# A change to a kernel

A Trainium2 kernel in raw Bass. Each change is traced through the code before it is run; then its result is given, and at the end why.

## The inputs

From the reference program:

~~~python
D_MODEL = 1024
BATCH = 1
SEQ = 256
DEPTH = 2
GRID_W = 64
CTX_LEN = 256
HEAD_DIM = 64
A_HEADS = 8
A_KV_HEADS = 2
A_WINDOW = 128
A_BLOCK = 128
B_HEADS = 8
NA_ROWS = 8
NA_COLS = 16
QA_W = A_HEADS * HEAD_DIM
KVA_W = A_KV_HEADS * HEAD_DIM
QKVB_W = B_HEADS * HEAD_DIM
EVEN_SPLITS = (QA_W, QA_W + KVA_W, QA_W + 2 * KVA_W, QA_W + 2 * KVA_W + QKVB_W, QA_W + 2 * KVA_W + 2 * QKVB_W)
EVEN_IN = QA_W + 2 * KVA_W + 3 * QKVB_W
EVEN_OUT = (A_HEADS + B_HEADS) * HEAD_DIM
C_HEADS = 16
C_Q_RANK = 384
C_KV_RANK = 256
C_NOPE = 64
C_ROPE = 32
C_V = 64
C_IN = C_Q_RANK + C_KV_RANK + C_ROPE
C_OUT = C_HEADS * C_V
Q_BLOCK = 128
D_FF = 4 * D_MODEL
N_EVEN = (DEPTH + 1) // 2
N_ODD = DEPTH // 2
ROPE_THETA = 10000.0
NORM_EPS = 1e-6
NEG_INF = -1e30
DEPTH_2 = 1
EPS = 1e-6
DN_HEADS = 4
DN_DK = 128
DN_DV = 128
DN_KEY = DN_HEADS * DN_DK
DN_VAL = DN_HEADS * DN_DV
DN_CONV = 3
CHUNK = 64
SC_WIDTH = 512
SC_CONV = 3
FN_GROUPS = 4
FN_GROUP_DIM = 128
N_BRANCH = 3
def setup_inputs(seed=0):
    out = dict(first_inputs(seed))
    for name, value in second_inputs(seed + 1).items():
        if name != "x":
            out[name + "_2"] = value
    return out
def setup_inputs(seed=0):
    import zlib
    import numpy as np
    out = dict(_drawn_inputs(seed))
    spreads = {}
    factors = {'norm_mix': 6.616,
     'a_q_norm': 8.0,
     'a_k_norm': 8.0,
     'a_sink': 8.0,
     'b_q_norm': 8.0,
     'b_k_norm': 8.0,
     'b_rpb': 8.0,
     'o_qa_norm': 8.0,
     'o_kva_norm': 6.375,
     'o_qn_nope': 8.0,
     'o_qn_rope': 8.0,
     'o_kn_nope': 8.0,
     'o_kn_rope': 8.0,
     'ctx_2': 52.552,
     'c_ctx_2': 64.0,
     'b_mod_2': 4.518,
     'norm1_g_2': 8.0,
     'dn_a_log_2': 3.57,
     'dn_dt_bias_2': 2.796,
     'dn_onorm_g_2': 200.0,
     'b_gate_2': 22.071,
     'norm2_g_2': 64.0,
     'final_g_2': 28.005,
     'w_fn_out_2': 5.574}
    for name, (base, spread) in spreads.items():
        noise = np.random.default_rng([zlib.crc32(name.encode()), seed]).standard_normal(out[name].shape)
        drawn = base * np.exp(spread * noise) if base else spread * noise
        out[name] = jnp.asarray(drawn.astype(out[name].dtype))
    for name, factor in factors.items():
        out[name] = (out[name] * factor).astype(out[name].dtype)
    return out
~~~

## The kernel

This version passes the check below. Parts that the changes do not touch are left out, as marked.

~~~python
from contextlib import ExitStack
import numpy as np
import concourse.bass as bass
from concourse import mybir
F32 = mybir.dt.float32
F32R = mybir.dt.float32r
ALU = mybir.AluOpType
ACT = mybir.ActivationFunctionType
AX = mybir.AxisListType
P = 128
D = 1024
DC = D // P
LAT = 256
TOK = 512
# ... lines 15 to 17 left out
GRID = 64
HD = 64
# ... lines 20 to 26 left out
SIDES = 2
EPS = 1e-6
MASKED = -1e30
# ... lines 30 to 36 stand in the diff
        out[name] = slice(at, at + n)
        at += n
    return out, at
PARAMS, N_PARAMS = columns(
    [("cond0", 16), ("cond2", 16), ("ada_b0", 96), ("ada_b1", 96), ("ada_b2", 96),
     ("norms0", 32), ("norms1", 32), ("norms2", 32),
     ("gain_even", 13), ("sink", 8),
# ... lines 44 to 50 stand in the diff
                    ("between", P * len(LEVELS)), ("within", P * len(LEVELS)),
# ... lines 52 to 59 left out
    for part, pos in enumerate((t // GRID, t % GRID)):
# ... lines 61 to 68 left out
def const_arrays():
    i, j = np.arange(P)[:, None], np.arange(P)[None, :]
    shared = np.zeros((P, N_SHARED), np.float32)
# ... lines 72 to 78 stand in the diff
    c0[:, C0["cos"]], c0[:, C0["sin"]] = np.tile(cos, (2, 1)), np.tile(sin, (2, 1))
    c0[:, C0["rot"]] = np.kron(np.eye(2), swap).T
    scale = HD ** 0.5
    q, k = np.arange(LAT)[:, None], np.arange(LAT)[None, :]
    window = np.where(np.abs(q - k) <= 128, 0.0, MASKED * scale)
    first = np.clip(q % GRID - 8, 0, GRID - 16)
    near = np.where((k % GRID >= first) & (k % GRID < first + 16), 0.0, MASKED * scale)
    for name, m in (("window", window), ("near", near)):
        c0[:, C0[name]] = m.reshape(2, P, LAT).transpose(1, 0, 2).reshape(P, 2 * LAT)
    c1 = np.zeros((P, N_C1), np.float32)
# ... lines 89 to 113 left out
WEIGHTS = {
# ... lines 115 to 124 left out
def build(nc, dram, out):
    with ExitStack() as ctx:
        def sb(name, *shape):
            return ctx.enter_context(nc.sbuf_tensor(name, [P, *shape], F32))
        sems = {}
        def sem(name):
            if name not in sems:
                sems[name] = ctx.enter_context(nc.semaphore(name))
            return sems[name]
# ... lines 134 to 138 left out
        ring = [sb(f"weights{r}", SLOT) for r in range(RING)]
        params = sb("params", N_PARAMS)
        shared = sb("shared", N_SHARED)
# ... lines 142 to 160 stand in the diff
            return consts[:, c0_at + s.start:c0_at + s.stop]
# ... lines 162 to 182 left out
        near = take(8, 2 * LAT)
# ... lines 184 to 197 left out
        def split_tensor(name, *shape, at=None):
# ... lines 199 to 208 left out
        w_hi = split_tensor("w_hi", PARTS, PART, P, at=parts_at)
        w_lo = split_tensor("w_lo", PARTS, PART, P, at=parts_at + PARTS * PART * P)
# ... lines 211 to 214 left out
        HID = {}
# ... lines 216 to 261 left out
        groups = {}
        opened = [0]
        closed = [0, 0]
        stream = []
        parts = []
        weights_in = [sem(f"weights_in{r}") for r in range(RING)]
        def filled(eng, tag):
            b, _, n = groups[tag]
            eng.wait_ge(psum_filled[b], n + 1)
        def drained(eng, tag):
            b, n, _ = groups[tag]
            eng.wait_ge(psum_drained[b], n + 1)
        def bank(tag):
            return banks[groups[tag][0]]
        def free(tag):
            return psum_drained[groups[tag][0]]
        def columns512(a):
            return a.rearrange("p a b -> p (a b)").rearrange("p (k c) -> p k c", c=512)
# ... lines 280 to 311 left out
        ATT = {
# ... lines 313 to 324 stand in the diff
        def q_items():
            return [dict(tag=("uq", i), rows=slice(0, MLA_QK), w=LAT, mat=k1("mean96")[0:MLA_QK, :], scale=1.0,
# ... lines 327 to 336 left out
        ROPE = {
# ... lines 338 to 349 left out
        def _(pe):
            mm = nc.tensor.matmul
            def open_group(tag, which=None):
                if which is None:
                    g = opened[0]
# ... lines 355 to 361 stand in the diff
                    groups[tag] = (b, n, closed[which % 2])
                if n:
# ... lines 364 to 371 stand in the diff
                stream.append([name, blk, None])
                pe.wait_ge(weights_in[n % RING], 16 * (n // RING + 1))
                rows, cols, _ = WEIGHTS[name]
                kc = rows // P
                return ring[n % RING][:, 0:kc * cols].rearrange("p (k c) -> p k c", c=cols)
            def release_block(tag):
                stream[-1][2] = tag
            def product(tag, kc, lhsT, rhs, rows=slice(0, P), width=TOK, before=None):
                b = open_group(tag)
                for k in range(kc):
                    if before:
                        before(k)
                    last = mm(b[rows, 0:width], lhsT(k), rhs(k), start=k == 0, stop=k == kc - 1)
                close(last, tag)
            def linear(name, act, width, before=None, tag=None, blocks=None, only=None):
                rows, cols, nb = WEIGHTS[name]
# ... lines 388 to 396 left out
            def split_linear(name, blocks, hi, lo, width, tag, before=None):
# ... lines 398 to 400 left out
                for blk in blocks:
                    stream.append([name, blk, None])
                    for mi in range(cols // P):
                        t = tag(m)
                        b = open_group(t)
                        for k0 in range(0, kc, PART):
# ... lines 407 to 409 left out
                            pe.wait_ge(sem("w_hi_ready"), q + 1)
                            pe.wait_ge(sem("w_lo_ready"), q + 1)
                            for k in range(k0, k0 + n):
# ... lines 413 to 417 left out
                                last = mm(b[:, 0:width], wl, hi(k), start=False, stop=k == kc - 1)
                            if k0 + n < kc:
                                used[0] += 1
                                last.then_inc(sem("part_used"), 1)
                                parts[-1][3] = used[0]
                        parts[-1][3] = t
                        close(last, t)
# ... lines 425 to 487 stand in the diff
                for c in range(DC):
                    pe.wait_ge(sem(f"{name}_sq"), c + 1)
                    ins = mm(b[:, 0:width], ones, sq[:, c % 2, 0:width], start=c == 0, stop=c == DC - 1)
                    if c < DC - 1:
                        ins.then_inc(sem(f"{name}_used"), 1)
                close(ins, t)
# ... lines 494 to 500 left out
            def rope(name, i):
                acts, rows, swap, _, _, _, src = ROPE[name]
# ... lines 503 to 506 left out
            def attention(name):
# ... lines 508 to 510 left out
                for i in range(n + lag + 1):
                    if i < n:
                        u = units[i]
                        t = (name, "s", i)
                        b = open_group(t)
                        ins = mm(b[:, 0:u["n"]], u["q"], u["k"], start=True, stop=u["bias"] is None)
# ... lines 517 to 524 stand in the diff
                        t = (name, "t", j)
# ... lines 526 to 531 left out
                    if i > lag:
# ... lines 533 to 538 left out
                        for kt, v in enumerate(u["v"]):
                            ins = mm(b[u["rows"], u["cols"]], v, a["probT"][j % 3][:, kt * P:(kt + 1) * P],
# ... lines 541 to 547 stand in the diff
                hi, lo = HID[f"mlp{n}"]
# ... lines 549 to 554 left out
                def down(q):
                    split_linear(f"mlp_down{n}", [2 * q, 2 * q + 1], lambda k: hi[:, (8 * q + k) % keep, :],
                                 lambda k: lo[:, (8 * q + k) % keep, :], width, lambda m: (f"mlp_down{n}", 8 * q + m),
# ... lines 558 to 569 stand in the diff
                for mi in range(4):
                    i = blk * 4 + mi
# ... lines 572 to 592 left out
            pe.wait_ge(sem("near_ready"), 1)
# ... lines 594 to 596 left out
            attention("even")
# ... lines 598 to 607 stand in the diff
                product(("cq", i), DC, lambda k: w[:, k, i * P:(i + 1) * P], lambda k: h[:, k, 0:LAT], width=LAT,
                        before=h_ready("mix1") if i == 0 else None)
            product(("ckv", 0), DC, lambda k: w[:, k, 384:512], lambda k: h[:, k, :])
            release_block(("ckv", 0))
            w = take_block("odd_in_b", 0)
# ... lines 613 to 619 stand in the diff
                    if i < n - 1:
# ... lines 621 to 661 left out
            attention("odd")
# ... lines 663 to 672 stand in the diff
                product(("ba", t), DC, lambda k: h[:, k, t * P:(t + 1) * P], lambda k: w[:, k, :], width=16,
# ... lines 674 to 758 left out
            for s in range(4):
# ... lines 760 to 774 left out
                for d in range(2):
# ... lines 776 to 780 left out
                        heads(("S", d, s), lambda hd: KD[d][:, hs(hd)], lambda hd: VN[d][:, hs(hd)])
# ... lines 782 to 788 stand in the diff
                for hd in range(DN_HEADS):
                    ins = nc.tensor.transpose(b[:, hs(hd)], otok[:, t, hs(hd)], ident)
# ... lines 791 to 797 left out
            linear("fn_out", lambda k: fnT[:, k, :], LAT, lambda k: drained(pe, ("f2", k)))
# ... lines 799 to 806 stand in the diff
                         lambda m: ("ffn_out", m), lambda k, m: pe.wait_ge(sem("ffn_hid"), k + 1) if m == 0 else None)
            norm("final", LAT)
        def part_free(eng, q):
            if q >= PARTS:
                end = parts[q - PARTS][3]
                if isinstance(end, tuple):
# ... lines 813 to 821 stand in the diff
        def split_part(w, q):
            return w[:, q % PARTS, 0:parts[q][2] // P, :]
# ... lines 824 to 839 left out
        def _(sp):
            def load(dst, src, s):
                sp.dma_start(dst, src).then_inc(sem(s), 16)
            load(params[:, :], dram["params"], "consts_in")
            for n, (name, blk, tag) in enumerate(stream):
                if n >= RING:
# ... lines 846 to 851 stand in the diff
                size = rows // P * cols
                load(ring[n % RING][:, 0:size], dram[name][blk], f"weights_in{n % RING}")
        @block.scalar
        def _(act):
            A = nc.scalar.activation
# ... lines 857 to 873 stand in the diff
                    if c >= 2:
                        act.wait_ge(sem(f"{name}_used"), c - 1)
                    A(sq[:, c % 2, 0:width], x[:, c, 0:width], ACT.Square).then_inc(sem(f"{name}_sq"), 1)
                t = (name, "ss")
# ... lines 878 to 884 stand in the diff
                    for s in range(width // LAT):
                        act.wait_ge(sem(f"{name}_m"), c * (width // LAT) + s + 1)
# ... lines 887 to 901 stand in the diff
# ... lines 902 to 905 left out
            def item_root(name, i):
# ... lines 907 to 911 left out
                A(root[it["rows"], i % 2, 0:it["w"]], bank(t)[it["rows"], 0:it["w"]], ACT.Sqrt,
                  bias=eps[it["rows"], :]).then_inc(free(t), 1)
# ... lines 914 to 916 left out
            split = [0]
            def split_until(end):
                while split[0] < end:
                    q = split[0]
                    split[0] += 1
                    n = parts[q][0]
                    act.wait_ge(weights_in[n % RING], 16 * (n // RING + 1))
                    part_free(act, q)
                    A(split_part(w_hi, q), raw_part(q), ACT.Copy).then_inc(sem("w_hi_ready"), 1)
# ... lines 926 to 932 left out
            def mlp(name, width, func, end):
# ... lines 934 to 941 left out
                for step, i in mlp_groups(name):
# ... lines 943 to 950 left out
                    ins.then_inc(free(tag) if name == "ffn" else sem(f"{name}_relu"), 1)
# ... lines 952 to 958 left out
            def attention(name):
                a = ATT[name]
# ... lines 961 to 970 stand in the diff
# ... lines 971 to 973 left out
                        A(a["prob"][i % 4][:, 0:u["n"]], bank(t)[:, 0:u["n"]], ACT.Exp, bias=stat[:, 1, i:i + 1],
                          scale=a["scale"], accum_out=stat[:, 2, i:i + 1]).then_inc(free(t), 1)
# ... lines 976 to 983 stand in the diff
                        filled(act, t)
                        if j >= 3:
# ... lines 986 to 998 stand in the diff
# ... lines 999 to 1004 left out
# ... lines 1005 to 1011 stand in the diff
            filled(act, ("cq", 2))
            act.dma_start(x[:, :, LAT:TOK], dram["ctx2"]).then_inc(sem("ctx2_in"), 16)
            for name, n, width, rank in (("cq", 3, LAT, Q_RANK), ("ckv", 2, TOK, KV_RANK)):
                for i in range(n):
# ... lines 1016 to 1020 left out
                    A(sq[:, i % 2, 0:width], bank((name, i))[:, 0:width], ACT.Square).then_inc(sem(f"{name}_sq"), 1)
# ... lines 1022 to 1048 left out
            attention("odd")
# ... lines 1050 to 1056 stand in the diff
                drained(e, ("mlp_down1", 24 + c))
# ... lines 1058 to 1060 left out
            A(beta, gsum[:, :, 0:8], ACT.Sigmoid).then_inc(sem("gate_parts"), 1)
            A(dtmp[:, 1], dtmp[:, 1], ACT.Exp, scale=-1.0).then_inc(sem("act_chain"), 1)
            A(decay[:, 0:8], par("a_log"), ACT.Exp).then_inc(sem("gate_parts"), 1)
            act.wait_ge(sem("act_chain"), 1)
            A(dtmp[:, 2], dtmp[:, 1], ACT.Ln, bias=1.0).then_inc(sem("gate_parts"), 1)
# ... lines 1066 to 1130 left out
            for s in range(4):
                for d in range(2):
                    if s:
                        filled(act, ("o2" if SCAN[d][s - 1] < 2 else "S", d, s - 1))
                    else:
# ... lines 1136 to 1143 stand in the diff
            for i in range(24):
                split_until(min(parts_before("gate"), PART_END[("gate", i)] + PARTS))
                filled(act, ("gate", i))
                A(gates[:, i, :], bank(("gate", i))[:, 0:LAT], ACT.Sigmoid, bias=par("b_gate")[:, i:i + 1])\
                    .then_inc(free(("gate", i)), 1)
            for i in range(5):
                if i < 4:
# ... lines 1151 to 1153 left out
                    A(sq[:, i % 2, 0:LAT], onT[:, i, :], ACT.Square).then_inc(sem("on_sq"), 1)
# ... lines 1155 to 1164 left out
            norm("final", LAT, lambda e, c: drained(e, ("ffn_out", c)), None)
# ... lines 1166 to 1170 left out
        def _(dve):
            V = nc.vector
            count = [0]
            def link(ins):
# ... lines 1175 to 1193 stand in the diff
                                            in1=g[:, 8 * at:8 * at + 8, :], op0=ALU.add, op1=ALU.mult))
            def norm(name, width, n, at):
                drained(dve, (name, "ss"))
                link(V.reciprocal(root[:, 0, 0:width], root[:, 0, 0:width]))
                for c in range(DC):
                    for s in range(width // LAT):
                        cols = slice(s * LAT, (s + 1) * LAT)
                        V.scalar_tensor_tensor(out=h[:, c, cols], in0=x[:, c, cols],
                                               scalar=gains[n][:, at + c, s:s + 1], in1=root[:, 0, cols],
                                               op0=ALU.mult, op1=ALU.mult).then_inc(sem(f"{name}_m"), 1)
# ... lines 1204 to 1225 left out
            def rope(name, i):
                acts, rows, _, cos, sin, tmp, src = ROPE[name]
# ... lines 1228 to 1231 left out
                V.tensor_tensor(tmp[rows, i % 2, :], bank(t)[rows, 0:LAT], sin[rows, :], ALU.mult)\
                    .then_inc(free(t), 1)
            def attention(name):
                a = ATT[name]
                units, n = a["units"], len(a["units"])
# ... lines 1237 to 1245 stand in the diff
                        filled(dve, t)
# ... lines 1247 to 1249 left out
                        else:
# ... lines 1251 to 1258 stand in the diff
                        drained(dve, (name, "s", j))
                        if u["sink"] is not None:
                            sinks[0] += 1
                            dve.wait_ge(sem("sink_exp"), sinks[0])
                            link(V.tensor_tensor(stat[:, 2, j:j + 1], stat[:, 2, j:j + 1], stat[:, 3, j:j + 1], ALU.add))
# ... lines 1264 to 1271 stand in the diff
                        V.tensor_copy(h[:, c, 0:a["width"]], bank((name, "o", c))[:, 0:a["width"]])\
                            .then_inc(free((name, "o", c)), 1)
            split = [0]
            def split_until(end):
                while split[0] < end:
                    q = split[0]
                    split[0] += 1
                    dve.wait_ge(sem("w_hi_ready"), q + 1)
                    part_free(dve, q)
                    V.tensor_tensor(split_part(w_lo, q), raw_part(q), split_part(w_hi, q).bitcast(F32), ALU.subtract)\
                        .then_inc(sem("w_lo_ready"), 1)
# ... lines 1283 to 1306 left out
            def mlp(name, width, end, n):
# ... lines 1308 to 1314 left out
                for step, i in mlp_groups(name):
# ... lines 1316 to 1331 left out
                    else:
# ... lines 1333 to 1335 left out
                        for s in range(width // LAT):
                            cols = slice(s * LAT, (s + 1) * LAT)
                            ins = V.scalar_tensor_tensor(out=x[:, i % 8, cols], in0=bank(t)[:, cols],
                                                         scalar=mod[n][:, 40 + i % 8, s:s + 1], in1=x[:, i % 8, cols],
# ... lines 1340 to 1375 stand in the diff
            for at, (name, n, width, dst) in enumerate((("cq", 3, LAT, cq), ("ckv", 2, TOK, ckv))):
                drained(dve, (name, "ss"))
                link(V.reciprocal(root[:, at, 0:width], root[:, at, 0:width]))
                for i in range(n):
# ... lines 1380 to 1383 left out
                    V.engine_nop().then_inc(free(t), 1)
                    V.engine_nop().then_inc(sem(f"{name}_scaled"), 1)
# ... lines 1386 to 1392 left out
            for i in range(8):
# ... lines 1394 to 1396 left out
                    rope("uq", 13 + i)
# ... lines 1398 to 1409 stand in the diff
            norm("mix2", TOK, 2, 0)
            for t in range(4):
                filled(dve, ("ba", t))
                V.tensor_copy(gsum[:, t, :], bank(("ba", t))[:, 0:16]).then_inc(free(("ba", t)), 1)
# ... lines 1414 to 1561 left out
            for s in range(4):
# ... lines 1563 to 1604 left out
                for d in range(2):
                    t = SCAN[d][s]
                    if s < 3:
# ... lines 1608 to 1616 left out
                        V.engine_nop().then_inc(free(("S", d, s)), 1)
                    if t < 2:
# ... lines 1619 to 1628 stand in the diff
            for c in range(DC):
# ... lines 1630 to 1640 left out
            for at, name in ((8, "sc_out"), (16, "fn_out"), (0, "dn_out")):
                for c in range(DC):
# ... lines 1643 to 1645 left out
                    V.tensor_tensor(gates[:, at + c, :], gates[:, at + c, :], bank(t)[:, 0:LAT], ALU.mult)\
                        .then_inc(free(t), 1)
# ... lines 1648 to 1654 left out
            residual("o2", 2, 16, LAT)
# ... lines 1656 to 1662 stand in the diff
            for c in range(DC):
                V.scalar_tensor_tensor(out=h[:, c, 0:LAT], in0=x[:, c, 0:LAT], scalar=par("final_g")[:, c:c + 1],
                                       in1=root[:, 0, 0:LAT], op0=ALU.mult, op1=ALU.mult).then_inc(sem("result"), 1)
        @block.gpsimd
        def _(pool):
            def rope(name, i):
                acts, rows, _, cos, _, tmp, src = ROPE[name]
# ... lines 1670 to 1738 left out
        return np.repeat(column(v), 2, axis=1)
# ... lines 1740 to 1746 left out
        return np.stack([column(u), column(v)], axis=2).reshape(P, -1)
# ... lines 1748 to 1787 left out
    par = np.zeros((P, N_PARAMS), np.float32)
# ... lines 1789 to 1795 left out
    near = a["b_rpb"][0][:, dr, dc].reshape(8, 2, P, LAT).transpose(2, 0, 1, 3).reshape(P, 8, 2 * LAT)
# ... lines 1797 to 1799 left out
    feeds, dram = {}, {}
# ... lines 1801 to 1803 left out
        dram[name] = nc.dram_tensor(f"in_{name}", v.shape, F32, kind="ExternalInput").ap()
    out = nc.dram_tensor("out_x", (P, DC, LAT), F32, kind="ExternalOutput").ap()
    build(nc, dram, out)
    got = run_bass_kernel_spmd(nc, [feeds], core_ids=[0]).results[0]["out_x"]
    return np.ascontiguousarray(got.transpose(2, 1, 0).reshape(1, LAT, D))
~~~

## The check

Each version is built for the chip and then run in the instruction-level simulator with its race detector on. The run must end, and the outputs must be finite and agree with the reference within bounds. A version can fail by a data race, a semaphore race, a deadlock, NaN or inf, wrong values, a read of memory that it has not written, or a refusal by the build. The simulator fills memory that was never written with NaN and refuses most reads of bytes that still belong to an earlier tile.

## Change 1, to the kernel above

~~~diff
--- before.py
+++ after.py
@@ -30,7 +30,10 @@
 LEVELS = [1, 2, 4, 8, 16, 32, 64]
 PART = 8
 PARTS = 3
-MAIN_BANKS = 6
+MAIN_BANKS = 5
+ADA_BANK = 5
+SIDE_BANKS = 6
+ADA_WIDE = 32
 def columns(sizes):
     at, out = 0, {}
     for name, n in sizes:
@@ -44,7 +47,7 @@
      ("gain_cq", 3), ("gain_ckv", 2), ("gain_q96", 1), ("gain_kn", 1), ("gain_kr", 1),
      ("conv_qkv", 36), ("conv_sc", 12), ("a_log", 8), ("dt_bias", 8), ("onorm", 1),
      ("b_gate", 24), ("final_g", 8)])
-SHARED, N_SHARED = columns([("ident", P), ("ones", P), ("eps", 1), ("stack", 2)])
+SHARED, N_SHARED = columns([("ident", P), ("ones", P), ("eps", 1), ("fold", ADA_WIDE)])
 C0, N_C0 = columns([("pair", P), ("rot", P), ("cos", LAT), ("sin", LAT), ("window", 2 * LAT), ("near", 2 * LAT)])
 C1, N_C1 = columns([("pair", P), ("mean96", MLA_QK), ("rot96", MLA_QK), ("cos96", LAT), ("sin96", LAT)])
 C2, N_C2 = columns([("until0", P), ("until1", P), ("off0", P), ("off1", P), ("offT0", P), ("offT1", P),
@@ -72,7 +75,7 @@
     shared[:, SHARED["ident"]] = i == j
     shared[:, SHARED["ones"]] = 1.0
     shared[:, SHARED["eps"]] = EPS
-    shared[0:4, SHARED["stack"]] = np.tile(np.eye(2), (2, 1))
+    shared[:, SHARED["fold"]] = np.tile(np.eye(ADA_WIDE), (P // ADA_WIDE, 1))
     c0 = np.zeros((P, N_C0), np.float32)
     c0[:, C0["pair"]] = (i // HD == j // HD) / HD
     cos, sin, swap = rope_tables(HD)
@@ -142,19 +145,19 @@
         consts = sb("consts", N_C2)
         mod = [sb(f"mod{n}", 48, SIDES) for n in range(3)]
         gains = [sb(f"gains{n}", 16, SIDES) for n in range(3)]
-        cond = sb("cond", 2, DC, SIDES)
-        cond_split = ctx.enter_context(nc.sbuf_tensor("cond_split", [P, 2, DC, 2 * SIDES], F32R))
+        cond = sb("cond", 2, DC, 2 * ADA_WIDE - SIDES)
         sq = sb("sq", 2, TOK)
         root = sb("root", 2, TOK)
         stat = sb("stat", 4, 64)
-        ada_row = sb("ada_row", 1, 512)
+        ada_row = root[:, 1, :]
         banks = [ctx.enter_context(nc.psum_tensor(f"bank{b}", [P, 512], F32)) for b in range(8)]
         def par(name):
             return params[:, PARAMS[name]]
         ident = shared[:, SHARED["ident"]]
         ones = shared[:, SHARED["ones"]]
         eps = shared[:, SHARED["eps"]]
-        stack = shared[0:4, SHARED["stack"]]
+        fold = shared[:, SHARED["fold"]]
+        cond_at = slice(ADA_WIDE - SIDES, ADA_WIDE)
         c0_at, c1_at = 0, N_C0
         def k0(name):
             s = C0[name]
@@ -313,12 +316,12 @@
             "even": dict(units=even_units(), scale=HD ** -0.5, prob=prob, probT=probT, width=TOK, lag=3),
             "odd": dict(units=odd_units(), scale=MLA_QK ** -0.5, prob=prob1, probT=probT1, width=LAT, lag=3),
         }
-        ADA_ORDER = [(n, blk) for n in range(3) for blk in range(12)]
-        ADA_PARTS = 4
-        ADA_START, ADA_SPLIT = 4, 29
-        ADA_NORM = 2
-        ada_steps = [i for i in range(1, 68) if i % 5][:2 * (ADA_SPLIT - ADA_START)]
-        ada_ends = [ada_steps[2 * b + 1] for b in range(ADA_SPLIT - ADA_START)]
+        ADA_BATCHES = [(0, 0, 4), (0, 4, 12), (1, 0, 12), (2, 0, 5), (2, 5, 12)]
+        ADA_ORDER = [(batch, n, blk) for batch, (n, lo, hi) in enumerate(ADA_BATCHES) for blk in range(lo, hi)]
+        ADA_ENDS = [sum(hi - lo for _, lo, hi in ADA_BATCHES[:batch + 1]) for batch in range(len(ADA_BATCHES))]
+        ADA_START, ADA_ATT = 4, 25
+        ada_steps = [1 + 8 * j // 3 for j in range(ADA_ATT)]
+        ada_ended = {ada_steps[ADA_ENDS[batch] - ADA_START - 1]: batch for batch in (1, 2, 3)}
         def even_items():
             return [dict(tag=("even", i), rows=slice(0, P), w=TOK, mat=k0("pair"), scale=1.0,
                          outs=[(slice(0, P), par("gain_even")[:, i:i + 1], qk[:, i, :])]) for i in range(13)]
@@ -355,7 +358,7 @@
                     opened[0] += 1
                     b, n = g % MAIN_BANKS, g // MAIN_BANKS
                 else:
-                    b = MAIN_BANKS + which % 2
+                    b = SIDE_BANKS + which % 2
                     n = sum(1 for t in groups.values() if t[0] == b)
                 groups[tag] = (b, n, n)
                 if which is not None:
@@ -364,8 +367,8 @@
                     pe.wait_ge(psum_drained[b], n)
                 return banks[b]
             def close(ins, tag):
-                if groups[tag][0] >= MAIN_BANKS:
-                    closed[groups[tag][0] - MAIN_BANKS] += 1
+                if groups[tag][0] >= SIDE_BANKS:
+                    closed[groups[tag][0] - SIDE_BANKS] += 1
                 ins.then_inc(psum_filled[groups[tag][0]], 1)
             def take_block(name, blk):
                 n = len(stream)
@@ -425,63 +428,31 @@
                         m += 1
                     stream[-1][2] = len(parts)
             used = [0]
-            ada = [0, 0]
-            def ada_turn():
-                split = ada[1] < ADA_SPLIT
-                n, blk = ADA_ORDER[ada[1]]
-                ada[1] += 1
-                drained(pe, ("ada", n, blk))
-                b = open_group(("adaT", n, blk))
+            ada = [0]
+            def ada_block():
+                batch, n, blk = ADA_ORDER[ada[0]]
+                _, lo, hi = ADA_BATCHES[batch]
+                row = SIDES * (blk - lo)
+                w = take_block(f"ada{n}", blk)
+                if ada[0] == 0:
+                    pe.wait_ge(sem("cond_ready"), 2)
+                if blk == lo and batch:
+                    pe.wait_ge(sem("ada_copied"), batch)
+                window = slice(ADA_WIDE - SIDES - row, 2 * ADA_WIDE - SIDES - row)
+                for k in range(DC):
+                    strip = slice(k % 4 * ADA_WIDE, (k % 4 + 1) * ADA_WIDE)
+                    ins = mm(banks[ADA_BANK][strip, :], cond[:, n // 2, k, window], w[:, k, :],
+                             start=blk == lo and k < 4, stop=blk == hi - 1 and k >= 4)
+                ins.then_inc(sem("ada_used"), 1)
+                ada[0] += 1
+                stream[-1][2] = ("ada_used", ada[0])
+            def ada_fold(batch):
+                pe.wait_ge(sem("ada_copied"), batch + 1)
+                b = open_group(("adaT", batch))
                 for mi in range(4):
-                    if split:
-                        ins = mm(b[:, 2 * mi:2 * mi + 2], ada_row[0:4, 0, mi * P:(mi + 1) * P], stack,
-                                 start=True, stop=True)
-                        continue
-                    ins = nc.tensor.transpose(b[:, 2 * mi:2 * mi + 2], ada_row[0:2, 0, mi * P:(mi + 1) * P],
-                                              ident[0:2, 0:2])
-                close(ins, ("adaT", n, blk))
-            def ada_part():
-                n, blk = ADA_ORDER[ada[0]]
-                t = ("ada", n, blk)
-                part = len(parts) % ADA_PARTS
-                if part == 0:
-                    stream.append([f"ada{n}", blk, None])
-                    open_group(t)
-                if part == ADA_PARTS - 1 and ada[1] < ada[0]:
-                    ada_turn()
-                q = len(parts)
-                parts.append([len(stream) - 1, part * PART * P, PART * P, None])
-                pe.wait_ge(sem("w_hi_ready"), q + 1)
-                pe.wait_ge(sem("w_lo_ready"), q + 1)
-                pe.wait_ge(sem("cond_hi"), 2)
-                pe.wait_ge(sem("cond_lo"), 2)
-                last_part = part == ADA_PARTS - 1
-                for k in range(2):
-                    c = cond_split[:, n // 2, 2 * part + k, :]
-                    for w in (w_hi, w_lo):
-                        last = mm(bank(t)[0:4, :], c, columns512(w[:, q % PARTS])[:, k, :],
-                                  start=part == 0 and k == 0 and w is w_hi, stop=last_part and k == 1 and w is w_lo)
-                if last_part:
-                    close(last, t)
-                    parts[-1][3] = t
-                    stream[-1][2] = len(parts)
-                    ada[0] += 1
-                else:
-                    used[0] += 1
-                    last.then_inc(sem("part_used"), 1)
-                    parts[-1][3] = used[0]
-            def ada_step():
-                n, blk = ADA_ORDER[ada[0]]
-                w = take_block(f"ada{n}", blk)
-                pe.wait_ge(sem("cond_ready"), 1 if n < 2 else 2)
-                if ada[1] < ada[0]:
-                    ada_turn()
-                ada[0] += 1
-                b = open_group(("ada", n, blk))
-                for k in range(DC):
-                    last = mm(b[0:2, :], cond[:, n // 2, k, :], w[:, k, :], start=k == 0, stop=k == DC - 1)
-                close(last, ("ada", n, blk))
-                release_block(("ada", n, blk))
+                    ins = mm(b[:, mi * ADA_WIDE:(mi + 1) * ADA_WIDE], ada_row[:, mi * P:(mi + 1) * P], fold,
+                             start=True, stop=True)
+                close(ins, ("adaT", batch))
             def norm(name, width):
                 t = (name, "ss")
                 b = open_group(t)
@@ -517,8 +488,6 @@
                         if u["bias"] is not None:
                             ins = mm(b[:, 0:LAT], ident, u["bias"], start=False, stop=True)
                         close(ins, t)
-                    if name == "even" and i in ada_steps:
-                        ada_part()
                     if lag <= i < n + lag:
                         j = i - lag
                         u = units[j]
@@ -541,7 +510,9 @@
                                      start=kt == 0, stop=kt == len(u["v"]) - 1)
                         ins.then_inc(sem(f"{name}_pv"), 1)
                     if name == "even" and i in ada_steps:
-                        ada_part()
+                        ada_block()
+                    if name == "even" and i - 2 in ada_ended:
+                        ada_fold(ada_ended[i - 2])
             def h_ready(name):
                 return lambda k: pe.wait_ge(sem(f"{name}_h"), k + 1)
             def mlp(n, width):
@@ -558,12 +529,12 @@
                                  lambda k, m: pe.wait_ge(sem(f"mlp{n}_hid"), 8 * q + k + 1) if m == 0 else None)
                 for step, q in MLP_ORDER[n]:
                     (up if step == "up" else down)(q)
-            pe.wait_ge(sem("consts_in"), 48)
-            for part in range(ADA_START * ADA_PARTS):
-                if part == ADA_NORM * ADA_PARTS:
-                    norm("mix0", TOK)
-                ada_part()
-            ada_turn()
+            pe.wait_ge(sem("consts_in"), 32)
+            norm("mix0", TOK)
+            for _ in range(ADA_START):
+                ada_block()
+            ada_fold(0)
+            pe.wait_ge(sem("c0_in"), 16)
             items = ITEMS["even"]
             for blk in range(3):
                 w = take_block("even_in", blk)
@@ -598,10 +569,10 @@
             linear("even_out", lambda k: h[:, k, :], TOK,
                    lambda k: drained(pe, ("even", "o", k)))
             norm("mlp0", TOK)
-            ada_step()
+            ada_block()
             mlp(0, TOK)
             norm("mix1", TOK)
-            ada_step()
+            ada_block()
             pe.wait_ge(sem("c1_in"), 16)
             w = take_block("odd_in", 0)
             for i in range(3):
@@ -613,7 +584,7 @@
             product(("ckv", 1), DC, lambda k: w[:, k, 0:P], lambda k: h[:, k, :])
             for name, n, width in (("cq", 3, LAT), ("ckv", 2, TOK)):
                 t = (name, "ss")
-                b = open_group(t)
+                b = open_group(t, which=n)
                 for i in range(n):
                     pe.wait_ge(sem(f"{name}_sq"), i + 1)
                     ins = mm(b[:, 0:width], ones, sq[:, i % 2, 0:width], start=i == 0, stop=i == n - 1)
@@ -663,10 +634,10 @@
             linear("odd_out", lambda k: h[:, k, 0:LAT], LAT,
                    lambda k: drained(pe, ("odd", "o", k)))
             norm("mlp1", LAT)
-            ada_step()
+            ada_block()
             mlp(1, LAT)
             norm("mix2", TOK)
-            ada_step()
+            ada_block()
             pe.wait_ge(sem("c2_in"), 16)
             w = take_block("in2_ba", 0)
             for t in range(4):
@@ -782,7 +753,8 @@
                     if t < 2:
                         heads(("o2", d, s), lambda hd: attnT[:, 2 * d + t, hs(hd)], lambda hd: VN[d][:, hs(hd)])
                 if s < 3:
-                    ada_step()
+                    ada_block()
+            ada_fold(4)
             for t in range(2):
                 pe.wait_ge(sem("o_ready"), t + 1)
                 b = open_group(("oT", t))
@@ -799,8 +771,6 @@
             linear("dn_out", lambda k: onT[:, k, :], LAT, lambda k: pe.wait_ge(sem("on_ready"), k + 1))
             linear("o2", lambda k: merged[:, k, :], LAT, lambda k: pe.wait_ge(sem("merged_ready"), k + 1))
             norm("ffn", LAT)
-            while ada[1] < 36:
-                ada_turn()
             split_linear("ffn_in", range(11), lambda k: h_hi[:, k, 0:LAT], lambda k: h_lo[:, k, 0:LAT], LAT,
                          lambda m: ("ffn_in", m), lambda k, m: pe.wait_ge(sem("ffn_h"), k + 1) if m == 0 else None)
             split_linear("ffn_out", range(8), lambda k: HID["ffn"][0][:, k, :], lambda k: HID["ffn"][1][:, k, :], LAT,
@@ -813,9 +783,6 @@
                     filled(eng, end)
                 else:
                     eng.wait_ge(sem("part_used"), end)
-        def ada_parts_by(i, ahead):
-            taken = ADA_START * ADA_PARTS + 2 * sum(1 for s in ada_steps if s <= i)
-            return min(ADA_SPLIT * ADA_PARTS, taken + ahead)
         def raw_part(q):
             n, at, size, _ = parts[q]
             return ring[n % RING][:, at:at + size].rearrange("p (k c) -> p k c", c=P)
@@ -846,6 +813,8 @@
                     last = stream[n - RING][2]
                     if isinstance(last, int):
                         sp.wait_ge(sem("w_lo_ready"), last)
+                    elif last[0] == "ada_used":
+                        sp.wait_ge(sem("ada_used"), last[1])
                     else:
                         filled(sp, last)
                 rows, cols, _ = WEIGHTS[name]
@@ -857,17 +826,14 @@
             def load(dst, src, s):
                 act.dma_start(dst, src).then_inc(sem(s), 16)
             load(shared[:, :], dram["shared"], "consts_in")
-            load(consts[:, 0:N_C0], dram["c0"], "consts_in")
             load(x[:, :, 0:LAT], dram["x"], "x_in")
             load(x[:, :, LAT:TOK], dram["ctx"], "x_in")
-            load(near[:, :, :], dram["near"], "near_in")
-            load(consts[:, N_C0:N_C0 + N_C1], dram["c1"], "c1_in")
-            act.wait_ge(sem("consts_in"), 48)
+            load(consts[:, 0:N_C0], dram["c0"], "c0_in")
+            act.wait_ge(sem("consts_in"), 32)
+            act.wait_ge(sem("cond_zero"), 1)
             for n, name in enumerate(("cond0", "cond2")):
-                A(cond[:, n, :, :], par(name).rearrange("p (k s) -> p k s", s=SIDES), ACT.Silu)\
+                A(cond[:, n, :, cond_at], par(name).rearrange("p (k s) -> p k s", s=SIDES), ACT.Silu)\
                     .then_inc(sem("cond_ready"), 1)
-                act.wait_ge(sem("cond_ready"), n + 1)
-                A(cond_split[:, n, :, 0:SIDES], cond[:, n, :, :], ACT.Copy).then_inc(sem("cond_hi"), 1)
             def norm(name, width, chunk_ready, shift):
                 for c in range(DC):
                     chunk_ready(act, c)
@@ -878,7 +844,6 @@
                 filled(act, t)
                 A(root[:, 0, 0:width], bank(t)[:, 0:width], ACT.Sqrt, bias=eps, scale=1.0 / D).then_inc(free(t), 1)
                 if shift is not None:
-                    ada_step()
                     norm_shift(name, width, *shift)
             def norm_shift(name, width, n, at):
                 for c in range(DC):
@@ -887,15 +852,11 @@
                         cols = slice(s * LAT, (s + 1) * LAT)
                         ins = A(h[:, c, cols], h[:, c, cols], ACT.Identity, bias=mod[n][:, at + c, s:s + 1])
                     ins.then_inc(sem(f"{name}_h"), 1)
-            ada = [0]
-            def ada_step():
-                n, blk = ADA_ORDER[ada[0]]
-                if ada[0]:
-                    filled(act, ("adaT", *ADA_ORDER[ada[0] - 1]))
-                rows = slice(0, 4 if ada[0] < ADA_SPLIT else 2)
-                ada[0] += 1
-                filled(act, ("ada", n, blk))
-                A(ada_row[rows, 0, :], bank(("ada", n, blk))[rows, :], ACT.Copy).then_inc(free(("ada", n, blk)), 1)
+            def ada_copy(batch):
+                act.wait_ge(sem("ada_used"), ADA_ENDS[batch])
+                if batch:
+                    filled(act, ("adaT", batch - 1))
+                A(ada_row, banks[ADA_BANK][:, :], ACT.Copy).then_inc(sem("ada_copied"), 1)
             def item_square(name, i):
                 it = ITEMS[name][i]
                 filled(act, it["tag"])
@@ -961,10 +922,8 @@
                 units, n = a["units"], len(a["units"])
                 lag = a["lag"]
                 for i in range(n + lag + 1):
-                    if name == "even":
-                        if i - 1 in ada_ends:
-                            ada_step()
-                        split_until(ada_parts_by(i, 1))
+                    if name == "even" and i - 1 in ada_ended:
+                        ada_copy(ada_ended[i - 1])
                     if i < n:
                         u = units[i]
                         t = (name, "s", i)
@@ -976,8 +935,6 @@
                         if u["sink"] is not None:
                             A(stat[:, 3, i:i + 1], par("sink")[:, u["sink"]:u["sink"] + 1], ACT.Exp,
                               bias=stat[:, 1, i:i + 1]).then_inc(sem("sink_exp"), 1)
-                    if name == "even":
-                        split_until(ada_parts_by(i, 2))
                     if lag <= i < n + lag:
                         j = i - lag
                         t = (name, "t", j)
@@ -986,13 +943,14 @@
                             act.wait_ge(sem(f"{name}_pv"), j - 2)
                         w = units[j]["n"]
                         A(a["probT"][j % 3][:, 0:w], bank(t)[:, 0:w], ACT.Copy).then_inc(free(t), 1)
-            for blk in range(ADA_START):
-                if blk == ADA_NORM:
-                    norm("mix0", TOK, lambda e, c: e.wait_ge(sem("x_in"), 32), None)
-                split_until(min(ADA_START * ADA_PARTS, (blk + 1) * ADA_PARTS + 2))
-                ada_step()
+            norm("mix0", TOK, lambda e, c: e.wait_ge(sem("x_in"), 32), None)
+            ada_copy(0)
             norm_shift("mix0", TOK, 0, 0)
             for i in range(13):
+                if i == 3:
+                    load(near[:, :, :], dram["near"], "near_in")
+                if i == 6:
+                    load(consts[:, N_C0:N_C0 + N_C1], dram["c1"], "c1_in")
                 item_square("even", i)
                 if i:
                     item_root("even", i - 1)
@@ -1005,7 +963,6 @@
             attention("even")
             norm("mlp0", TOK, lambda e, c: drained(e, ("even_out", c)), None)
             split_until(split[0] + PARTS - 1)
-            ada_step()
             split_norm("mlp0", TOK, 0, 24)
             mlp("mlp0", TOK, ACT.Relu, parts_before("mlp_down0"))
             norm("mix1", TOK, lambda e, c: drained(e, ("mlp_down0", 24 + c)), (1, 0))
@@ -1050,7 +1007,6 @@
             act.dma_start(consts[:, 0:N_C2], dram["c2"]).then_inc(sem("c2_in"), 16)
             norm("mlp1", LAT, lambda e, c: drained(e, ("odd_out", c)), None)
             split_until(split[0] + PARTS - 1)
-            ada_step()
             split_norm("mlp1", LAT, 1, 24)
             mlp("mlp1", LAT, ACT.Relu, parts_before("mlp_down1"))
             def mix2_ready(e, c):
@@ -1136,8 +1092,7 @@
                         act.wait_ge(sem("TT_ready"), 8)
                         filled(act, ("tt", len(LEVELS) - 1, 3))
                     copy_out(("vn", d, s), VN[d])
-                if s < 3:
-                    ada_step()
+            ada_copy(4)
             filled(act, ("oT", 1))
             for c in range(DC):
                 A(gate_hi[:, c, :], h[:, c, 0:LAT], ACT.Copy).then_inc(sem("gate_in_hi"), 1)
@@ -1175,19 +1130,17 @@
                 count[0] += 1
                 ins.then_inc(sem("vector_chain"), 1)
                 dve.wait_ge(sem("vector_chain"), count[0])
-            ada = [0]
-            def ada_turn():
-                n, blk = ADA_ORDER[ada[0]]
-                ada[0] += 1
-                t = ("adaT", n, blk)
+            def ada_bias(batch):
+                n, lo, hi = ADA_BATCHES[batch]
+                t = ("adaT", batch)
                 filled(dve, t)
-                cols = slice(4 * blk, 4 * blk + 4)
-                V.tensor_tensor(mod[n][:, cols, :], bank(t)[:, 0:8].rearrange("p (m s) -> p m s", s=SIDES),
-                                par(f"ada_b{n}").rearrange("p (m s) -> p m s", s=SIDES)[:, cols, :], ALU.add)\
+                got = bank(t)[:, 0:4 * ADA_WIDE].rearrange("p (m b s) -> p b m s", m=4, s=SIDES)[:, 0:hi - lo, :, :]
+                at = slice(4 * lo, 4 * hi)
+                V.tensor_tensor(mod[n][:, at, :].rearrange("p (b m) s -> p b m s", m=4), got,
+                                par(f"ada_b{n}").rearrange("p (b m s) -> p b m s", m=4, s=SIDES)[:, lo:hi, :, :], ALU.add)\
                     .then_inc(free(t), 1)
+                drained(dve, t)
             def ada_gains(n, at):
-                for blk in range(4 + 6 * at):
-                    drained(dve, ("adaT", n, blk))
                 g = par(f"norms{n}").rearrange("p (m s) -> p m s", s=SIDES)
                 link(V.scalar_tensor_tensor(out=gains[n][:, 8 * at:8 * at + 8, :],
                                             in0=mod[n][:, 8 + 24 * at:16 + 24 * at, :], scalar=1.0,
@@ -1237,9 +1190,8 @@
                 sinks = [0]
                 lag = a["lag"]
                 for i in range(n + lag + 2):
-                    if name == "even":
-                        if i - 1 in ada_ends[1:]:
-                            ada_turn()
+                    if name == "even" and i - 3 in ada_ended:
+                        ada_bias(ada_ended[i - 3])
                     if i < n:
                         u = units[i]
                         t = (name, "s", i)
@@ -1251,8 +1203,6 @@
                             ins = V.tensor_scalar(stat[:, 1, i:i + 1], stat[:, 0, i:i + 1], -a["scale"],
                                                   nsink[:, u["sink"]:u["sink"] + 1], ALU.mult, ALU.min)
                         ins.then_inc(sem(f"{name}_nb"), 1)
-                    if name == "even":
-                        split_until(ada_parts_by(i, 1))
                     if 1 <= i < n + 1:
                         j = i - 1
                         u = units[j]
@@ -1264,8 +1214,6 @@
                         link(V.reciprocal(stat[:, 2, j:j + 1], stat[:, 2, j:j + 1]))
                         pr = a["prob"][j % 4][:, 0:u["n"]]
                         V.tensor_scalar(pr, pr, stat[:, 2, j:j + 1], None, ALU.mult).then_inc(sem(f"{name}_p"), 1)
-                    if name == "even":
-                        split_until(ada_parts_by(i, 2))
                     if i >= lag + 2 and units[i - lag - 2]["last"]:
                         c = units[i - lag - 2]["c"]
                         dve.wait_ge(sem(f"{name}_pv"), i - lag - 1)
@@ -1340,36 +1288,31 @@
                                                          op0=ALU.mult, op1=ALU.add)
                         ins.then_inc(free(t), 1)
             nsink = stat[:, 3, 56:64]
-            dve.wait_ge(sem("consts_in"), 48)
-            for n in range(2):
-                dve.wait_ge(sem("cond_hi"), n + 1)
-                V.tensor_tensor(cond_split[:, n, :, SIDES:], cond[:, n, :, :],
-                                cond_split[:, n, :, 0:SIDES].bitcast(F32), ALU.subtract).then_inc(sem("cond_lo"), 1)
-            split_until(ADA_START * ADA_PARTS)
-            for _ in range(ADA_START):
-                ada_turn()
+            V.memset(cond[:, :, :, :], 0.0).then_inc(sem("cond_zero"), 1)
+            dve.wait_ge(sem("consts_in"), 32)
+            ada_bias(0)
             ada_gains(0, 0)
             dve.wait_ge(sem("x_in"), 32)
             norm("mix0", TOK, 0, 0)
-            dve.wait_ge(sem("near_in"), 16)
             link(V.tensor_scalar(nsink, par("sink"), -1.0, None, ALU.mult))
-            for hd in range(8):
-                ins = V.scalar_tensor_tensor(out=near[:, hd, :], in0=near[:, hd, :], scalar=HD ** 0.5,
-                                             in1=k0("near"), op0=ALU.mult, op1=ALU.add)
-            link(ins)
-            V.engine_nop().then_inc(sem("near_ready"), 1)
             for i in range(13):
                 item_scale("even", i)
+                if i == 9:
+                    dve.wait_ge(sem("c0_in"), 16)
+                    dve.wait_ge(sem("near_in"), 16)
+                    for hd in range(8):
+                        ins = V.scalar_tensor_tensor(out=near[:, hd, :], in0=near[:, hd, :], scalar=HD ** 0.5,
+                                                     in1=k0("near"), op0=ALU.mult, op1=ALU.add)
+                    link(ins)
+                    V.engine_nop().then_inc(sem("near_ready"), 1)
             for i in range(5):
                 rope("even", i)
             attention("even")
             residual("even_out", 0, 16, TOK)
-            ada_turn()
             ada_gains(0, 1)
             split_until(split[0] + PARTS - 1)
             split_norm("mlp0", TOK, 0, 24)
             mlp("mlp0", TOK, parts_before("mlp_down0"), 0)
-            ada_turn()
             ada_gains(1, 0)
             dve.wait_ge(sem("c1_in"), 16)
             norm("mix1", TOK, 1, 0)
@@ -1398,12 +1341,10 @@
                 item_scale("uk", i)
             attention("odd")
             residual("odd_out", 1, 16, LAT)
-            ada_turn()
             ada_gains(1, 1)
             split_until(split[0] + PARTS - 1)
             split_norm("mlp1", LAT, 1, 24)
             mlp("mlp1", LAT, parts_before("mlp_down1"), 1)
-            ada_turn()
             ada_gains(2, 0)
             dve.wait_ge(sem("c2_in"), 16)
             dve.wait_ge(sem("ctx2_in"), 16)
@@ -1619,10 +1560,9 @@
                         filled(dve, ("o2", d, s))
                         link(V.tensor_tensor(otok[:, t, :], otok[:, t, :], bank(("o2", d, s))[:, :], ALU.add))
                         V.engine_nop().then_inc(free(("o2", d, s)), 1)
-                if s < 3:
-                    ada_turn()
             V.engine_nop().then_inc(sem("o_ready"), 1)
             V.engine_nop().then_inc(sem("o_ready"), 1)
+            ada_bias(4)
             for t in range(2):
                 filled(dve, ("oT", t))
                 V.tensor_copy(onT[:, :, t * P:(t + 1) * P], by_head(bank(("oT", t))[:, :])).then_inc(free(("oT", t)), 1)
@@ -1656,7 +1596,6 @@
             ada_gains(2, 1)
             split_until(split[0] + PARTS - 1)
             split_norm("ffn", LAT, 2, 24)
-            ada_turn()
             mlp("ffn", LAT, parts_before("ffn_out"), 2)
             drained(dve, ("final", "ss"))
             link(V.reciprocal(root[:, 0, 0:LAT], root[:, 0, 0:LAT]))
~~~

### Trace

1. Hunks in order.
 - `MAIN_BANKS` 6 to 5. Bank 5 becomes `ADA_BANK`, and banks 6 and 7 stay as side banks.
 - `stack` becomes `fold`, [128,32].
 - `cond` grows to [P,2,8,62]. `cond_split` goes, and `ada_row` becomes `root[:, 1, :]`.
 - The schedule becomes five batches. `ada_part`, `ada_step` and `ada_turn` become `ada_block` and `ada_fold` (PE), `ada_copy` (ACT) and `ada_bias` (DVE).
 - The cq/ckv sums move to side banks.
 - `consts_in` goes from 48 to 32, and `c0_in` is new. The `near` and c1 loads move later.
 - The ring release gains `("ada_used", k)`. The split calls inside even attention go.

2. Schedule. `ADA_ENDS` = 4, 12, 24, 29, 36.
 - `ada_steps` is 1 + 8j//3 for j = 0..24: 1, 3, 6, ..., 65, all distinct.
 - `ada_ended` holds steps[7]=19 for batch 1, steps[19]=51 for batch 2 and steps[24]=65 for batch 3.
 - The old steps were drawn below 68, which matches 64 units with lag 3. PE runs i to 67 and folds at 21, 53, 67. ACT copies at 20, 52, 66. DVE runs to 68 and adds the bias at 22, 54, 68.
 - Blocks: 4 + 25 + 4 around the norms + 3 in the scan = 36. The counts agree.

3. Window arithmetic. `cond_at` is 30:32.
 - For row 0 the window is 30:62, so the data sit at rows 0 and 1. For block 11 of batch 2, row = 22 and the window is 8:40, so the data sit at 22 and 23.
 - Every other column is zero from `V.memset(cond...)`. ACT waits `cond_zero` 1 before Silu, and PE waits `cond_ready` 2. All 62 columns are therefore written before the first read.

4. Bank 5 accumulation. For the first block of a batch, k=0..3 use `start` on strips 0, 32, 64, 96; k=4..7 and later blocks add.
 - Does one strip's `start` clear another's bits? The Trainium skill's PSUM page gives a zero region of one bank times the quadrants written, so each strip clears only its own.
 - Each later block adds its two rows and zeros elsewhere, so rows 0..31 are all written.
 - An output at partition 96 is a legal column tile on the skill's TensorE page (0/32/64/96).
 - Column tiles of one bank may be written together; all K are 128, so there is one row tile. This closes.

5. Bank 5 handoff. ACT waits `ada_used >= ADA_ENDS[batch]`, copies and raises `ada_copied`.
 - The next batch's first block waits `ada_copied` at `batch`. Batch 2 starts at step 22 and needs 2, raised at ACT i=20. Batch 4 starts after attention and needs 4, raised at ACT i=66.
 - `open_group` gives only g%5 or 6 and 7, so no other printed group enters bank 5.

6. Fold. `ada_row` chunk transposed times `fold` gives out[m,j] as the sum of the four strips at row j.
 - Columns mi*32+j fill 0:128 of one bank. Each is single-shot, so a repeated `start` loses nothing.
 - `ada_bias` views the columns as (m=4, b=16, s=2), takes b below hi-lo, and writes `mod` at 4*blk+mi. Bias `(b m s)` with b=12 matches 96 columns.
 - The PSUM operand has three free dimensions with one tensor input from PSUM, which DVE permits. The last `drained` closes the same-engine read of `mod` by `ada_gains`.

7. Does `root[:, 1, :]` collide with its other users?
 - Batch 0: PE reads it in the fold. ACT next writes root row 1 in `item_root("even", 1)`, after `norm_shift`, which waits `mix0_m`. DVE raises that after `ada_bias(0)` saw `adaT 0` filled.
 - Batch 1: ACT writes at i=20. The last DVE read of row 1 is in item 11. ACT attention runs behind `even_nb`, which DVE raises after all items.
 - Batches 2 and 3 wait `filled(adaT batch-1)`.
 - Batch 4: ACT then waits `filled(("oT", 1))`, which PE fills after the fold, before the onorm loop reuses root. `norm` uses row 0 only. Closed on the printed lines.

8. Which `mod` columns are needed when?
 - Batch 0 gives 0:16; `ada_gains(0,0)` needs 8:16 and the shift 0:8.
 - Batch 1 gives the rest of n=0 before `residual("even_out")`. Batch 2 gives all of n=1.
 - Batch 3 gives n=2 columns 0:20, enough for `ada_gains(2,0)`.
 - `residual("o2", 2, 16)` reads 16:24 after `ada_bias(4)`.

9. Five main banks. In attention each iteration opens s and t. The group five back of s_i is t at iteration i-3; that of t is s at i-2. ACT drains both in its own earlier iterations.
 - cq0..2 and ckv0..1 fill all five banks until scaled, and their sums now use `which=n`: 3%2 = bank 7, 2%2 = bank 6.
 - DVE scales only after those sums, so a main bank there would have closed a cycle; the side banks avoid it.
 - The scan's group sequence is left out in part; the printed drains there follow group order.

10. Start order and deadlock. PE: norm mix0, four blocks, fold 0. ACT: Silu, norm mix0, copy 0 (waits `ada_used` 4), then shift. DVE: bias 0, gains, norm.
 - Each wait looks back along this chain.
 - At the end, ACT `ada_copy(4)` waits 36, reached at s=2. PE's fold waits `ada_copied` 5. DVE posts `o_ready` before `ada_bias(4)`, so nothing circles.

11. Later loads. `consts_in` is now params + shared = 32. PE waits `c0_in` before the items, whose mean uses `k0("pair")`.
 - Any rope on a scaled item, on DVE or GpSimd, descends from that product and so follows c0.
 - DVE waits `c0_in` and `near_in` at i=9; ACT issues near at i=3, with no dependence on scale 9.
 - `near_ready` still precedes even attention on PE.

12. Ring. `stream[-1][2] = ("ada_used", ada[0])` is tested before `filled`, on a single-producer semaphore attached to the eighth matmul. The Trainium skill states that matmuls complete in order, so slot reuse is safe.
 - Parts now start at 0 in mlp0. `parts_before` is left out; printed uses index `parts` alone.

13. Space. Removed: 128 + 256 + 2048 = 2432 B. Added: 3968 + 120 = 4088 B. The growth is 1656 B per partition; the total cannot be formed.

14. Forecast: no printed line breaks order or values. The riskiest new access is ACT's overwrite of `root[:, 1, :]`, closed by `filled(act, ("adaT", batch - 1))` and the `mix0_m` and `oT` waits. What remains uncertain is left-out scan groups on five banks and the space total. A pass is expected.

Verdict before the run: it passes the check (chance of passing: 77 in 100).

### Result

The version passed the check. It also gave the right result on a Trainium2 chip.

## Why change 1 passed

A near version deadlocked:

~~~text
DeadlockException: Deadlock detected!
simulate(): machine quiescent with 18 timeline(s) still parked — deadlock:
  core 0 I-11194: parked on SemWait { wait: SyncWait { sync_type: semaphore, id: 144, ant_name: Some("cq_used"), wait_mode: sem_ge_imm, wait_value: Some(1), wait_reg: None }, receive_overhead_ns: 8 }
  core 0 I-14277: parked on SemWait { wait: SyncWait { sync_type: semaphore, id: 111, ant_name: Some("psum_drained3"), wait_mode: sem_ge_imm, wait_value: Some(48), wait_reg: None }, receive_overhead_ns: 7 }
[cut]
~~~

From that version to this one:

~~~diff
--- before.py
+++ after.py
@@ -585,5 +585,5 @@
             for name, n, width in (("cq", 3, LAT), ("ckv", 2, TOK)):
                 t = (name, "ss")
-                b = open_group(t)
+                b = open_group(t, which=n)
                 for i in range(n):
                     pe.wait_ge(sem(f"{name}_sq"), i + 1)
~~~

The tightest place is the latent-projection norm once `MAIN_BANKS` is 5. `("cq", 0)` to `("cq", 2)` and `("ckv", 0)` to `("ckv", 1)` take all five main banks. DVE frees the cq banks only after `drained(dve, (name, "ss"))`, so the sum of squares must not need one of them.

`b = open_group(t, which=n)` keeps it right. Since `b = SIDE_BANKS + which % 2`, n=3 gives bank 7 and n=2 gives bank 6.

The near version differs only in `open_group(t)`. There the sum is the sixth main group, so it returns to the bank of `("cq", 0)`. DVE parks on `psum_drained3` at 48, in `drained(dve, (name, "ss"))`, and PE waits in that `open_group`. ACT parks on `cq_used` at 1, which PE raises only after a first sum matmul. DVE waits for the sum before scaling, so the cycle closes. The message gives the two parked waits. The code gives the rule: a group must not open in a bank whose drain depends on that group.

The shared accumulator bank holds because `start` clears only the quadrants written (the Trainium skill, PSUM) and each next batch waits `ada_copied`.

The trace in hindsight. Step 9 decided it: it named the five full banks and the cycle that the side banks avoid, which the near version's run confirms. One part of it is false: "In attention each iteration opens s and t." `ada_fold` also opens `("adaT", batch)` in a main bank at iterations 21, 53 and 67, and `(name, "o", c)` groups exist. Counting the fold alone, five back of s at iteration 22 is s at iteration 20, not t at 19. The pass shows that the real rotation ends.

Step 2 took 64 units from the old step range, since `even_units` is not printed. Steps 9, 12 and 13 left the scan groups, `parts_before` and the space total open; the pass settles them.

To carry over. When the number of rotating PSUM banks is cut, count the groups that stay open together at each norm over several products, and check that the sum they wait on does not need one of their own banks.
